# A change to a kernel

A Trainium2 kernel in Tile. Each change is traced through the code before it is run; then its result is given, and at the end why.

## The inputs

From the reference program:

~~~python
D_MODEL = 2048
BATCH = 1
SEQ = 256
DEPTH = 2
GRID_W = 64
MIX_WIDTH = D_MODEL
HALF = MIX_WIDTH // 2
HEAD_DIM = 128
NA_HEADS = HALF // HEAD_DIM
NA_WIN_ROWS_MAX = 8
NA_WIN_COLS = 16
HG_HEADS = HALF // HEAD_DIM
HG_EXPAND = 128
HG_FDIM = HG_HEADS * HG_EXPAND
HG_VDIM = HALF // HG_HEADS
HG_CHUNK = 64
POOL_WINDOWS = (2, 4, 8, 16)
POOL_GROUPS = len(POOL_WINDOWS)
POOL_GROUP_DIM = HALF // POOL_GROUPS
GQA_Q_HEADS = HALF // HEAD_DIM
GQA_KV_HEADS = 2
KV_W = GQA_KV_HEADS * HEAD_DIM
Q_BLOCK = 128
ROPE_THETA = 10000.0
FFN_HIDDEN = -(-8 * D_MODEL // (3 * 256)) * 256
AB_IN = 3 * HALF + 2 * HG_FDIM + HG_FDIM + 2 * HALF
CD_IN = HALF + HALF + 2 * KV_W
N_AB = (DEPTH + 1) // 2
N_CD = DEPTH // 2
DN_ALPHA = (2 * DEPTH) ** 0.25
DN_BETA = (8 * DEPTH) ** -0.25
LN_EPS = 1e-5
RMS_EPS = 1e-6
kernel_name = "hybrid_natten_hgrn2_pool_gqa_encoder"
_drawn_inputs = setup_inputs
def setup_inputs(seed: int = 0) -> dict:
    key = jax.random.key(seed)
    ks = jax.random.split(key, 19)
    n = jax.random.normal
    f32 = jnp.float32
    return {
        "x": n(ks[0], (BATCH, SEQ, D_MODEL), f32),
        "ab_w_in": n(ks[1], (N_AB, D_MODEL, AB_IN), f32) * D_MODEL ** -0.5,
        "ab_w_out": n(ks[2], (N_AB, MIX_WIDTH, D_MODEL), f32) * (MIX_WIDTH ** -0.5 * DN_BETA),
        "na_rpb": 0.1 * n(ks[3], (N_AB, NA_HEADS, 2 * NA_WIN_ROWS_MAX - 1, 2 * NA_WIN_COLS - 1), f32),
        "hg_lb_logits": 0.5 * n(ks[4], (N_AB, HG_FDIM), f32),
        "hg_norm_w": 1.0 + 0.1 * n(ks[5], (N_AB, HALF), f32),
        "cd_w_in": n(ks[6], (N_CD, D_MODEL, CD_IN), f32) * D_MODEL ** -0.5,
        "cd_w_out": n(ks[7], (N_CD, MIX_WIDTH, D_MODEL), f32) * (MIX_WIDTH ** -0.5 * DN_BETA),
        "pool_w": n(ks[8], (N_CD, POOL_GROUPS, POOL_GROUP_DIM, POOL_GROUP_DIM), f32) * POOL_GROUP_DIM ** -0.5,
        "pool_scale": 1.0 + 0.1 * n(ks[9], (N_CD, HALF), f32),
        "d_q_norm": 1.0 + 0.1 * n(ks[10], (N_CD, HEAD_DIM), f32),
        "d_k_norm": 1.0 + 0.1 * n(ks[11], (N_CD, HEAD_DIM), f32),
        "ln_mix_g": 1.0 + 0.1 * n(ks[12], (DEPTH, D_MODEL), f32),
        "ln_mix_b": 0.02 * n(ks[13], (DEPTH, D_MODEL), f32),
        "ffn_w_gate": n(ks[14], (DEPTH, D_MODEL, FFN_HIDDEN), f32) * D_MODEL ** -0.5,
        "ffn_w_up": n(ks[15], (DEPTH, D_MODEL, FFN_HIDDEN), f32) * D_MODEL ** -0.5,
        "ffn_w_down": n(ks[16], (DEPTH, FFN_HIDDEN, D_MODEL), f32) * (FFN_HIDDEN ** -0.5 * DN_BETA),
        "ln_ffn_g": 1.0 + 0.1 * n(ks[17], (DEPTH, D_MODEL), f32),
        "ln_ffn_b": 0.02 * n(ks[18], (DEPTH, D_MODEL), f32),
    }
def setup_inputs(seed=0):
    import zlib
    import numpy as np
    out = dict(_drawn_inputs(seed))
    spreads = {}
    factors = {'na_rpb': 8.0, 'hg_norm_w': 3.546, 'd_q_norm': 8.0, 'd_k_norm': 8.0, 'pool_scale': 2.727}
    for name, (base, spread) in spreads.items():
        noise = np.random.default_rng([zlib.crc32(name.encode()), seed]).standard_normal(out[name].shape)
        drawn = base * np.exp(spread * noise) if base else spread * noise
        out[name] = __import__('jax').numpy.asarray(drawn.astype(out[name].dtype))
    for name, factor in factors.items():
        out[name] = (out[name] * factor).astype(out[name].dtype)
    return out
~~~

## The kernel

This version passes the check below. Parts that the changes do not touch are left out, as marked.

~~~python
import math
from contextlib import ExitStack
import numpy as np
import concourse.bass as bass
import concourse.tile as tile
from concourse import mybir
from concourse._compat import with_exitstack
from concourse.masks import make_identity
F32 = mybir.dt.float32
F32R = mybir.dt.float32r
I32 = mybir.dt.int32
AF = mybir.ActivationFunctionType
ALU = mybir.AluOpType
PSUM = bass.MemoryType.PSUM
P = 128
T = 256
NT = T // P
D = 2048
KT = D // P
NCH = 512
HEADS = 8
HID = 5632
NHC = HID // NCH
GRID_W = 64
NA_COLS = 16
POOL_WINDOWS = (2, 4, 8, 16)
EDGE = max(POOL_WINDOWS) // 2
LEVELS = (1, 2, 4, 8, 16, 32, 64)
ALPHA = 4.0 ** 0.25
LN_EPS = 1e-5
RMS_EPS = 1e-6
QSCALE = 128 ** -0.5
FILL = -3.0e38
A_Q, A_K, A_V, H_Q, H_FF, H_FB, H_I, H_G = (8 * i for i in range(8))
def ab_plan():
    def chunk(kind, i):
        if kind in ("g", "v"):
            return [(H_G if kind == "g" else A_V) + 4 * i + a for a in range(4)]
        first, second = {"hgz": (H_FF, H_FB), "hgq": (H_Q, H_I), "qk": (A_Q, A_K)}[kind]
        return [first + 2 * i, first + 2 * i + 1, second + 2 * i, second + 2 * i + 1]
    return [((kind, i), chunk(kind, i)) for kind, i in AB_ORDER]
def cd_plan():
    return [
        ("kv", list(range(16, 20))),
        (("q", 0), list(range(8, 12))),
        (("c", 0), list(range(0, 4))),
        (("q", 1), list(range(12, 16))),
        (("c", 1), list(range(4, 8))),
    ]
AB_ORDER = (('hgz', 0), ('hgq', 0), ('hgz', 1), ('hgq', 1), ('g', 0), ('v', 0), ('qk', 0), ('qk', 1), ('hgz', 2), ('hgq', 2), ('hgz', 3), ('hgq', 3), ('v', 1), ('qk', 2), ('qk', 3), ('g', 1))
AB_OUT_GROUPS = (2, 0, 1, 3)
CD_OUT_GROUPS = (2, 0, 1, 3)
FIRST_STEP = 5
HELD = 6
FREE = 7
PHASES = ((0, 1, 2), (3, 4, 5, 6), (7, 8, 9, 10))
@with_exitstack
def trunk(ctx: ExitStack, tc: tile.TileContext, a, out):
    nc = tc.nc
    mult, add, sub = ALU.mult, ALU.add, ALU.subtract
    cp = ctx.enter_context(tc.tile_pool(name="cp", bufs=1))
    wp = ctx.enter_context(tc.tile_pool(name="wp", bufs=1))
    ap_ = ctx.enter_context(tc.tile_pool(name="acts", bufs=1))
    sm = ctx.enter_context(tc.tile_pool(name="sm", bufs=4))
    ps = ctx.enter_context(tc.tile_pool(name="ps", bufs=1, space=PSUM))
    mhalf = cp.tile([P, 32], F32, name="mhalf")[:, :8]
    nc.gpsimd.memset(mhalf, -0.5)
    ident = cp.tile([P, P], F32, name="ident")
    make_identity(nc, ident)
    def acc():
        return ps.tile([P, NCH], F32, tag="acc", name="acc", bufs=3)
    def trp():
        return ps.tile([P, NCH], F32, tag="tr", name="tr", bufs=2)
    def mxp():
        return ps.tile([P, NCH], F32, tag="mx", name="mx", bufs=3)
    def transpose(o, src, eye):
        return nc.tensor.transpose(o, src, eye)
    def split(hi, lo, src):
        nc.scalar.copy(hi, src)
        nc.vector.tensor_tensor(lo, src, hi.bitcast(F32), op=sub)
    pending = []
    rings = [(wp, 6)]
    turn = [0]
    def open_ring(pool, bufs):
        rings.append((pool, bufs))
        turn[0] = -12
    ahead = []
    held = [0]
    last_load = [None]
    first = [True]
    def load_half(src, between=()):
        behind = ahead if held[0] > 0 else ()
        held[0] -= 1
        slots = [r for r in rings for _ in range(r[1])]
        pool, bufs = rings[0] if turn[0] < 0 else slots[turn[0] * 3 % len(slots) if len(slots) % 3 else turn[0] % len(slots)]
        turn[0] += 1
        with tc.high_priority(offset=400):
            raw = wp.tile([P, 2, NCH], F32, tag="raw", name="raw", bufs=4)
            hi = pool.tile([P, 2, NCH], F32R, tag="whi", name="whi", bufs=bufs)
            lo = pool.tile([P, 2, NCH], F32R, tag="wlo", name="wlo", bufs=bufs)
            parts = 1 + len(between)
            n = 2 // parts
            for i in range(parts):
                if i:
                    between[i - 1]()
                s = slice(i * n, (i + 1) * n)
                load = nc.sync.dma_start(raw[:, s, :], src[:, s, :])
                if first[0]:
                    tc.keep_in_program_order(load)
                last_load[0] = load.ins
                with ExitStack() as order:
                    for ins in behind:
                        order.enter_context(tc.issue_after(ins))
                    split(hi[:, s, :], lo[:, s, :], raw[:, s, :])
        return hi, lo
    def mm_chunk(halves, lhs, outs, tok_major=False, after=None, before=None):
        n = len(halves)
        loaded = []
        def step():
            if next(pending[0], None) is None:
                pending.pop()
        def mms(i, tok, pin=False):
            hi, lo = loaded[i]
            k0 = halves[i][1]
            for kk in range(2):
                xh, xl = lhs(tok, k0 + kk)
                first = i == 0 and kk == 0
                last = i == n - 1 and kk == 1
                mm3(outs[tok], (xh, xl), (hi[:, kk, :], lo[:, kk, :]), first, last, pin)
        if tok_major:
            for i, (src, _) in enumerate(halves):
                if pending and i >= FREE:
                    held[0] = 1
                loaded.append(load_half(src))
            for tok in range(NT):
                for i in range(n):
                    if pending and i >= FIRST_STEP:
                        step()
                    mms(i, tok, True)
                    if pending and tok == 0:
                        held[0] = HELD
                while pending:
                    step()
                if after:
                    after(tok)
        else:
            for i, (src, _) in enumerate(halves):
                loaded.append(load_half(src, before(i) if before else ()))
                for tok in range(NT):
                    mms(i, tok)
            if after:
                for tok in range(NT):
                    after(tok)
    def rstd_of(var, n, scale=None, eps=LN_EPS):
        r = sm.tile([P, 8], F32, tag="rstd", name="rstd", bufs=6)
        if scale is None:
            nc.vector.tensor_scalar(r[:, :n], var, eps, None, op0=add)
        else:
            nc.vector.tensor_scalar(r[:, :n], var, scale, eps, op0=mult, op1=add)
        nc.gpsimd.tensor_tensor(r[:, :n], r[:, :n], mhalf[:, :n], op=ALU.pow)
        return r
    def new_xT():
        xh = [ap_.tile([P, KT, P], F32R, tag=f"xTh{t}", name=f"xTh{t}") for t in range(NT)]
        xl = [ap_.tile([P, KT, P], F32R, tag=f"xTl{t}", name=f"xTl{t}") for t in range(NT)]
        return xh, xl
    def new_yT():
        yh = ap_.tile([P, 4, T], F32R, tag="yTh", name="yTh", bufs=4)
        yl = ap_.tile([P, 4, T], F32R, tag="yTl", name="yTl", bufs=4)
        return yh, yl
    def x_lhs(xT):
        return lambda tok, k: (xT[0][tok][:, k, :], xT[1][tok][:, k, :])
    def y_lhs(groups):
        def f(tok, k):
            g = groups[k // 4]
            s = slice(tok * P, (tok + 1) * P)
            return g[0][:, k % 4, s], g[1][:, k % 4, s]
        return f
    def transpose4(src, hi, lo):
        t = trp()
        for k in range(4):
            transpose(t[:, k * P : (k + 1) * P], src[:, k * P : (k + 1) * P], ident)
        v = t.rearrange("p (k t) -> p k t", k=4)
        split(hi, lo, v)
    def split_tile(pool, shape, src, tag, bufs=1):
        hi = pool.tile(shape, F32R, tag=tag + "h", name=tag + "h", bufs=bufs)
        lo = pool.tile(shape, F32R, tag=tag + "l", name=tag + "l", bufs=bufs)
        if src is not None:
            split(hi, lo, src)
        return hi, lo
    def mm3(o, lhs, rhs, start, stop, pin=False):
        for n, (a, b) in enumerate(((1, 0), (0, 0), (0, 1))):
            ins = nc.tensor.matmul(o, lhs[a], rhs[b], start=start and n == 0, stop=stop and n == 2)
            if pin:
                tc.keep_in_program_order(ins)
    def at(pair, *ix):
        return pair[0][ix], pair[1][ix]
    def residual_tools(res, gam, bet, betT):
        stats = [sm.tile([P, 4, 6], F32, tag=f"st{t}", name=f"st{t}", bufs=1) for t in range(NT)]
        def evac(tok, n, psum, start, last):
            r = res[tok][:, n * NCH : (n + 1) * NCH]
            if start:
                nc.vector.scalar_tensor_tensor(r, r, ALPHA, psum, op0=mult, op1=add)
            else:
                nc.vector.tensor_tensor(r, r, psum, op=add)
            if last:
                nc.vector.bn_stats(stats[tok][:, n, :], r)
        def norm(tok, xT=None, out_rows=None):
            mv = sm.tile([P, 2], F32, tag="mv", name="mv", bufs=2)
            nc.vector.bn_aggr(mv, stats[tok])
            rstd = rstd_of(mv[:, 1:2], 1)
            def cols(j):
                s = slice(j * NCH, (j + 1) * NCH)
                return res[tok][:, s], gam[:, s], bet[:, s]
            def centre(j):
                r, g, _ = cols(j)
                return nc.vector.scalar_tensor_tensor(r, r, mv[:, 0:1], g, op0=sub, op1=mult)
            def scale(j):
                r, _, b = cols(j)
                return nc.vector.scalar_tensor_tensor(r, r, rstd[:, 0:1], b, op0=mult, op1=add)
            def store(j):
                nc.sync.dma_start(out_rows[tok * P : (tok + 1) * P, j * NCH : (j + 1) * NCH], cols(j)[0])
            if out_rows is None:
                for j in range(4):
                    dve = centre(j)
                for j in range(4):
                    r = cols(j)[0]
                    act = nc.scalar.activation(r, r, AF.Copy, scale=rstd[:, 0:1])
                ahead[:] = [dve.ins, act.ins]
                pending.append(flip(tok, xT))
            else:
                for j in (3, 0, 1):
                    tc.keep_in_program_order(centre(j))
                r, _, b = cols(3)
                nc.scalar.activation(r, r, AF.Copy, scale=rstd[:, 0:1])
                nc.gpsimd.tensor_tensor(r, r, b, op=add)
                for j in (0, 1, 2):
                    if j == 2:
                        tc.keep_in_program_order(centre(j))
                    tc.keep_in_program_order(scale(j))
                    store(j)
                store(3)
        def flip(tok, xT):
            for j in range(4):
                s = slice(j * NCH, (j + 1) * NCH)
                r = res[tok][:, s]
                with tc.high_priority(offset=1000):
# ... lines 247 to 249 left out
                    for part in range(2):
                        for k in range(4):
                            hi, lo = xT[0][tok][:, 4 * j + k, :], xT[1][tok][:, 4 * j + k, :]
                            tk, bk = t[:, k * P : (k + 1) * P], betT[:, 4 * j + k : 4 * j + k + 1]
                            if part == 0:
                                nc.scalar.activation(hi, tk, AF.Identity, bias=bk)
                            else:
                                nc.vector.scalar_tensor_tensor(lo, tk, bk, hi.bitcast(F32), op0=add, op1=sub)
                nc.gpsimd.tensor_tensor(r, r, bet[:, s], op=add)
                yield j
        return evac, norm
    def load_gb(pool, i, which):
        g = pool.tile([P, D], F32, tag="gam", name="gam", bufs=1)
        b = pool.tile([P, D], F32, tag="bet", name="bet", bufs=1)
        nc.sync.dma_start(g, a[f"ln_{which}_g"][i : i + 1, :].to_broadcast([P, D]))
        nc.sync.dma_start(b, a[f"ln_{which}_b"][i : i + 1, :].to_broadcast([P, D]))
        bT = pool.tile([P, 64], F32, tag="betT", name="betT", bufs=1)[:, :KT]
        nc.sync.dma_start(bT, a[f"ln_{which}_bT"][i])
        return g, b, bT
    def out_proj(w, order, groups, res, gb):
        evac, norm = residual_tools(res, *gb)
        lhs = y_lhs(groups)
        xT = new_xT()
        for n in range(4):
            outs = [acc() for _ in range(NT)]
            halves = [(w[n, 2 * g + i], 4 * g + 2 * i) for g in order for i in range(2)]
            def after(tok):
                with tc.high_priority(offset=1000 if n == 3 else 0):
                    evac(tok, n, outs[tok], True, True)
                    if n == 3:
                        norm(tok, xT)
            mm_chunk(halves, lhs, outs, tok_major=(n == 3), after=after)
        return xT
    def ffn(fp, layer, xT, res, gb, last):
        evac, norm = residual_tools(res, *gb)
        lhs = x_lhs(xT)
        new = None if last else new_xT
        nxt = [None]
        for pi, chunks in enumerate(PHASES):
            groups = {}
            for c in chunks:
                first = pi == 0 and c == 0
                gouts = [acc() for _ in range(NT)]
                sil = {}
                def silu(tok):
                    sil[tok] = fp.tile([P, NCH], F32, tag="sil", name="sil", bufs=3)
                    nc.scalar.activation(sil[tok], gouts[tok], AF.Silu)
                mm_chunk([(a[f"gate{layer}"][c, i], 2 * i) for i in range(8)], lhs, gouts, tok_major=first, after=silu)
                uouts = [acc() for _ in range(NT)]
                groups[c] = new_yT()
                def gated(tok):
                    nc.vector.tensor_tensor(sil[tok], sil[tok], uouts[tok], op=mult)
                    s = slice(tok * P, (tok + 1) * P)
                    transpose4(sil[tok], groups[c][0][:, :, s], groups[c][1][:, :, s])
                mm_chunk([(a[f"up{layer}"][c, i], 2 * i) for i in range(8)], lhs, uouts, after=gated)
            end = pi == len(PHASES) - 1
            if end and not last:
                nxt[0] = new_xT()
            gl = [groups[c] for c in chunks]
            for n in range(4):
                outs = [acc() for _ in range(NT)]
                halves = [(a[f"down{layer}"][n, 2 * c + i], 4 * ci + 2 * i) for ci, c in enumerate(chunks) for i in range(2)]
                def after(tok):
                    with tc.high_priority(offset=1000 if end and n == 3 else 0):
                        evac(tok, n, outs[tok], pi == 0, end)
                        if end and n == 3:
                            norm(tok, nxt[0], out if last else None)
                mm_chunk(halves, y_lhs(gl), outs, tok_major=(end and n == 3), after=after)
        return nxt[0]
    def attend(pool, probs, v_of):
        pts = []
        for p in probs:
            t = trp().rearrange("p (k q) -> p k q", k=NT)
            for kt in range(NT):
                for qt in range(NT):
                    transpose(t[:, kt, qt * P : (qt + 1) * P], p[:, qt, kt * P : (kt + 1) * P], ident)
            pts.append(split_tile(pool, [P, NT, T], t, "pt", 2))
        o = mxp().rearrange("p (h q) -> p h q", h=2)
        for h, pt in enumerate(pts):
            for kt in range(NT):
                mm3(o[:, h, :], v_of(h, kt), at(pt, slice(None), kt), kt == 0, kt == NT - 1)
        return o
    def exp_rows(pool, src, nm):
        e = pool.tile([P, NT, T], F32, tag="e", name="e", bufs=2)
        z = sm.tile([P, NT], F32, tag="z", name="z")
        for qt in range(NT):
            nc.scalar.activation(e[:, qt, :], src[:, qt, :], AF.Exp, bias=nm[:, qt : qt + 1], accum_out=z[:, qt : qt + 1])
        rz = sm.tile([P, NT], F32, tag="rz", name="rz")
        nc.vector.reciprocal(rz, z)
        for qt in range(NT):
            nc.vector.tensor_scalar(e[:, qt, :], e[:, qt, :], rz[:, qt : qt + 1], None, op0=mult)
        return e
    def ab_mixer(mp, xT, yT):
        def load_x(i):
            if i % 2:
                return ()
            x0 = mp.tile([P, NT, 4, P], F32, tag=("nat", "nat", "att", "obn")[i // 2], name="x0", bufs=2 - i // 4)
            s = slice(2 * i, 2 * i + 4)
            def part(tok):
                with tc.high_priority(offset=400):
                    tc.keep_in_program_order(nc.sync.dma_start(x0[:, tok], a["xT"][tok, :, s, :]))
                    split(xT[0][tok][:, s, :], xT[1][tok][:, s, :], x0[:, tok])
# ... lines 352 to 356 left out
        masks = mp.tile([P, len(LEVELS) + 1, P], I32, name="masks", bufs=1)
        colmask = mp.tile([P, GRID_W], F32, name="colmask", bufs=1)
        normw = mp.tile([P, HEADS * P], F32, name="normw", bufs=1)
        lg, ex, rs, lbp, lb, om = (sm.tile([P, HEADS], F32, name=n, bufs=1) for n in ("lg", "ex", "rs", "lbp", "lb", "om"))
        def constants_in():
            first[0] = False
            with tc.issue_after(last_load[0]):
                nc.sync.dma_start(lg, a["lb_logits"])
                nc.sync.dma_start(masks, a["level_masks"])
                nc.sync.dma_start(normw, a["hg_norm_w"][0:1, :].to_broadcast([P, HEADS * P]))
                nc.sync.dma_start(colmask, a["col_mask"])
            nc.vector.tensor_tensor(ex, lg, lg, op=sub)
            nc.scalar.activation(ex, ex, AF.Exp)
            nc.vector.reciprocal(rs, ex)
            nc.vector.tensor_tensor(lbp, ex, rs, op=mult)
            nc.vector.tensor_tensor(lb, lbp, lbp, op=sub)
            nc.vector.tensor_scalar(om, lb, -1.0, 1.0, op0=mult, op1=add)
        lhs = x_lhs(xT)
        obn, hg, vn = {}, {}, {}
        def pair(tag, bufs=2):
            return mp.tile([P, 2, T], F32, tag=tag, name=tag, bufs=bufs)
        def nat(outs, scale=None):
            t = mp.tile([P, NT, NCH], F32, tag="nat", name="nat", bufs=2)
            for tok in range(NT):
                if scale is None:
                    nc.scalar.copy(t[:, tok, :], outs[tok])
                else:
                    nc.scalar.activation(t[:, tok, :256], outs[tok][:, :256], AF.Copy, scale=scale)
                    nc.scalar.copy(t[:, tok, 256:], outs[tok][:, 256:])
            return t
        def pairT(t, col):
            q = trp().rearrange("p (h t) -> p h t", h=2)
            for h in range(2):
                for tok in range(NT):
                    transpose(
                        q[:, h, tok * P : (tok + 1) * P], t[:, tok, col + h * P : col + (h + 1) * P], ident
                    )
            return q
# ... lines 395 to 409 left out
        def hgq(i, outs):
            st = hg.pop(i)
            Pf, Pb, kf, kb = st["Pf"], st["Pb"], st["kf"], st["kb"]
            t = mp.tile([P, NT, 256], F32, tag="nat", name="natq", bufs=2)
            v = mp.tile([P, NT, 256], F32, tag="hv", name="hv", bufs=1)
# ... lines 415 to 425 left out
            att = mp.tile([P, 2, 4, P], F32, tag="att", name="att", bufs=1)
            def scores(kk, qq, cross):
                m = mxp().rearrange("p (g t) -> p g t", g=4)
                for h in range(2):
# ... lines 430 to 439 left out
            def mask(l):
                return masks[:, l : l + 1, :].to_broadcast([P, 4, P])
            for l, m in enumerate(LEVELS + (P,)):
                def cut(x, which):
                    return x.rearrange("p h (b w m) -> p (h b) w m", w=2, m=m)[:, :, which, :]
# ... lines 445 to 458 left out
                    def total(x, which, e):
                        return cut(x, which)[:, :, e : e + 1].to_broadcast([P, g, m])
# ... lines 461 to 478 left out
            ss = sm.tile([P, 4], F32, tag="ss", name="ss")
            j = mp.tile([P, P], F32, tag="junk", name="junk", bufs=1)
# ... lines 481 to 485 left out
            if i % 2 == 0:
                obn[i // 2] = mp.tile([P, NT, NCH], F32, tag="obn", name="obn", bufs=1)
# ... lines 488 to 501 left out
        def gate(j, outs):
            for tok in range(NT):
                sg = mp.tile([P, NCH], F32, tag="gsg", name="gsg", bufs=1)
                nc.scalar.activation(sg, outs[tok], AF.Sigmoid)
                nc.vector.tensor_tensor(sg, sg, outs[tok], op=mult)
                nc.vector.tensor_tensor(sg, sg, obn[j][:, tok, :], op=mult)
                s = slice(tok * P, (tok + 1) * P)
                transpose4(sg, yT[2 + j][0][:, :, s], yT[2 + j][1][:, :, s])
        def vals(j, outs):
            vn[j] = split_tile(mp, [P, NT, NCH], None, "av")
            for tok in range(NT):
                split(vn[j][0][:, tok, :], vn[j][1][:, tok, :], outs[tok])
        def natten(i, outs):
# ... lines 515 to 518 left out
            for h in range(2):
                bias = mp.tile([P, NT, T], F32, tag="bias", name="bias", bufs=2)
# ... lines 521 to 529 left out
            for h in range(2):
                bias = biases[h]
                s_ps = mxp().rearrange("p (q k) -> p q k", q=NT)
                for qt in range(NT):
                    q = at(qT, slice(None), h, slice(qt * P, (qt + 1) * P))
                    mm3(s_ps[:, qt, :], q, at(kT, slice(None), h), True, True)
                mx = sm.tile([P, NT], F32, tag="mx", name="mx")
                for qt in range(NT):
                    nc.vector.tensor_tensor_reduce(
# ... lines 539 to 542 left out
                        scalar=FILL,
                        op0=add,
                        op1=ALU.max,
                        accum_out=mx[:, qt : qt + 1],
                    )
                nm = sm.tile([P, NT], F32, tag="nm", name="nm")
                nc.vector.tensor_scalar(nm, mx, -1.0, None, op0=mult)
                probs.append(exp_rows(mp, bias, nm))
            col = [((2 * i + h) % 4) * P for h in range(2)]
            o = attend(mp, probs, lambda h, kt: at(vn[i // 2], slice(None), kt, slice(col[h], col[h] + P)))
            g, k0 = i // 2, 2 * (i % 2)
            split(yT[g][0][:, k0 : k0 + 2, :], yT[g][1][:, k0 : k0 + 2, :], o)
        do = {"hgz": hgz, "hgq": hgq, "g": gate, "v": vals, "qk": natten}
        for c, ((kind, i), _) in enumerate(ab_plan()):
            outs = [acc() for _ in range(NT)]
            mm_chunk([(a["ab_in"][c, n], 2 * n) for n in range(8)], lhs, outs, before=load_x if c == 0 else None)
            if c == 0:
                constants_in()
            do[kind](i, outs)
    def cd_mixer(mp, xT, yT):
        cc = mp.tile([P, NT, P], F32, name="cc", bufs=1)
        sn = mp.tile([P, NT, P], F32, name="sn", bufs=1)
        nc.sync.dma_start(cc, a["rope_cos"])
        nc.sync.dma_start(sn, a["rope_sin"])
        nw = {}
        for n in ("q", "k"):
            nw[n] = mp.tile([P, P], F32, name=f"nw{n}", bufs=1)
            nc.sync.dma_start(nw[n], a[f"d_{n}_norm"][0:1, :].to_broadcast([P, P]))
        nc.vector.tensor_scalar(nw["q"], nw["q"], QSCALE, None, op0=mult)
        pscale = mp.tile([P, 64], F32, name="pscale", bufs=1)[:, :8]
        nc.sync.dma_start(pscale, a["pool_scale"])
        rcount = mp.tile([P, 4, 2, EDGE], F32, name="rcount", bufs=1)
        nc.sync.dma_start(rcount, a["rcount"])
        band = mp.tile([P, 4, NT, T], F32R, name="band", bufs=1)
        for g in range(0, 4, 2):
            s = slice(g, g + 2)
            raw = wp.tile([P, 2, NT, T], F32, tag="raw", name="braw", bufs=4)
            nc.sync.dma_start(raw, a["band"][:, s])
            nc.scalar.copy(band[:, s], raw)
        lhs = x_lhs(xT)
        st = {}
        def normed(src, nh, w, tok):
            ss = sm.tile([P, 4], F32, tag="ss", name="ss")
            j = mp.tile([P, P], F32, tag="junk", name="junk", bufs=1)
# ... lines 587 to 589 left out
            x = mp.tile([P, 4, P], F32, tag="rx", name="rx", bufs=2)
            for h in range(nh):
                nc.vector.scalar_tensor_tensor(x[:, h, :], src[:, h, :], rstd[:, h : h + 1], w, op0=mult, op1=mult)
            y = mp.tile([P, 4, P], F32, tag="ry", name="ry", bufs=1)
# ... lines 594 to 606 left out
        def kv(outs):
            v = split_tile(mp, [P, NT, 256], None, "dv")
            t = trp().rearrange("p (h t) -> p h t", h=2)
            for tok in range(NT):
                split(v[0][:, tok, :], v[1][:, tok, :], outs[tok][:, 256:])
                x = normed(outs[tok][:, :256].rearrange("p (h d) -> p h d", d=P), 2, nw["k"], tok)
                for h in range(2):
                    transpose(t[:, h, tok * P : (tok + 1) * P], x[:, h, :], ident)
            st["v"], st["kT"] = v, split_tile(mp, [P, 2, T], t, "dkT")
        def q(j, outs):
# ... lines 617 to 624 left out
            for hp in range(2):
                probs = []
                for h in range(2):
# ... lines 628 to 631 left out
                    nm = sm.tile([P, NT], F32, tag="nm", name="nm")
# ... lines 633 to 636 left out
        def pool(j, outs):
            c = split_tile(mp, [P, NT, NCH], None, "cn")
            for tok in range(NT):
                split(c[0][:, tok, :], c[1][:, tok, :], outs[tok])
            for gg in range(2):
                g = 2 * j + gg
                pw = mp.tile([P, 2, T], F32, tag="pw", name="pw", bufs=2)
                nc.sync.dma_start(pw, a["pool_w"][:, g])
                pt_ps = mxp().rearrange("p (c t) -> p c t", c=2)
                for ct in range(2):
                    col = gg * 256 + ct * P
                    for tt in range(NT):
                        for e in (1, 0):
                            nc.tensor.matmul(
                                pt_ps[:, ct, :],
                                c[e][:, tt, col : col + P],
                                band[:, g, tt, :],
                                start=(tt == 0 and e == 1),
                                stop=(tt == NT - 1 and e == 0),
                            )
                pt = mp.tile([P, 2, T], F32, tag="ppt", name="ppt", bufs=1)
                nc.vector.tensor_copy(pt, pt_ps)
                for e, s in ((0, slice(0, EDGE)), (1, slice(T - EDGE, T))):
                    nc.vector.tensor_tensor(
                        pt[:, :, s], pt[:, :, s], rcount[:, g : g + 1, e, :].to_broadcast([P, 2, EDGE]), op=mult
                    )
                y_ps = mxp().rearrange("p (c t) -> p c t", c=2)
                for dt in range(2):
                    for ct in range(2):
                        w = pw[:, ct, dt * P : (dt + 1) * P]
                        nc.tensor.matmul(y_ps[:, dt, :], w, pt[:, ct, :], start=(ct == 0), stop=(ct == 1))
                for dt in range(2):
                    k = 2 * gg + dt
                    sc = pscale[:, 2 * g + dt : 2 * g + dt + 1]
                    hi, lo = yT[j][0][:, k, :], yT[j][1][:, k, :]
                    nc.scalar.activation(hi, y_ps[:, dt, :], AF.Identity, scale=sc)
                    nc.vector.scalar_tensor_tensor(lo, y_ps[:, dt, :], sc, hi.bitcast(F32), op0=mult, op1=sub)
        for c, (kind, _) in enumerate(cd_plan()):
            outs = [acc() for _ in range(NT)]
            mm_chunk([(a["cd_in"][c, n], 2 * n) for n in range(8)], lhs, outs, tok_major=(c == 0))
            if kind == "kv":
                kv(outs)
            elif kind[0] == "q":
                q(kind[1], outs)
            else:
                pool(kind[1], outs)
    xT = new_xT()
    yT = [new_yT() for _ in range(4)]
    with tc.tile_pool(name="ab", bufs=1) as mp:
        ab_mixer(mp, xT, yT)
    rp = ctx.enter_context(tc.tile_pool(name="res", bufs=1))
    res = [rp.tile([P, D], F32, name=f"res{t}") for t in range(NT)]
    for tok in range(NT):
        nc.sync.dma_start(res[tok], a["x"][tok * P : (tok + 1) * P, :])
    open_ring(ctx.enter_context(tc.tile_pool(name="wx", bufs=1)), 2)
    with tc.tile_pool(name="f0", bufs=1) as fp:
        open_ring(fp, 3)
        xT = out_proj(a["ab_out"], AB_OUT_GROUPS, yT, res, load_gb(fp, 0, "mix"))
        xT = ffn(fp, 0, xT, res, load_gb(fp, 0, "ffn"), False)
    rings.pop()
    yT = [new_yT() for _ in range(4)]
    with tc.tile_pool(name="cd", bufs=1) as mp:
        cd_mixer(mp, xT, yT)
    with tc.tile_pool(name="f1", bufs=1) as fp:
        open_ring(fp, 3)
        xT = out_proj(a["cd_out"], CD_OUT_GROUPS, yT, res, load_gb(fp, 1, "mix"))
        ffn(fp, 1, xT, res, load_gb(fp, 1, "ffn"), True)
def constants():
    i = np.arange(P)
    x = i[:, None] ^ i[None, :]
    masks = np.stack([(x >= m) & (x < 2 * m) for m in LEVELS] + [x == 0], axis=1).astype(np.int32)
    col = np.arange(GRID_W)
    start = np.clip(col - NA_COLS // 2, 0, GRID_W - NA_COLS)
    inside = (col[None, :] >= start[:, None]) & (col[None, :] < start[:, None] + NA_COLS)
    colmask = np.tile(np.where(inside, 0.0, FILL), (2, 1)).astype(np.float32)
    pos = np.arange(T)
    band = np.zeros((4, T, T), np.float32)
    rcount = np.ones((4, T), np.float32)
    for g, w in enumerate(POOL_WINDOWS):
        lo, hi = np.clip(pos - w // 2, 0, T), np.clip(pos + w // 2, 0, T)
        for t in range(T):
            n = hi[t] - lo[t]
            band[g, lo[t] : hi[t], t] = 1.0 if n < w else 1.0 / w
            band[g, t, t] -= n if n < w else 1.0
            if n < w:
                rcount[g, t] = np.float32(1.0) / np.float32(n)
    rcount = np.stack([rcount[:, :EDGE], rcount[:, -EDGE:]], axis=1)
    band = band.reshape(4, NT, P, T).transpose(2, 0, 1, 3)
    nf = P // 4
    inv = (np.float32(10000.0) ** (-np.arange(nf, dtype=np.float32) / np.float32(nf))).astype(np.float32)
    row, c = (pos // GRID_W).astype(np.float32), (pos % GRID_W).astype(np.float32)
    ang = np.concatenate([row[:, None] * inv, c[:, None] * inv], axis=-1)
    cos, sin = np.cos(ang), np.sin(ang)
    cc = np.repeat(cos, 2, axis=-1)
    sn = np.stack([-sin, sin], axis=-1).reshape(T, P)
    lay = lambda t: t.reshape(NT, P, P).transpose(1, 0, 2)
    return {
        "level_masks": masks,
        "col_mask": colmask,
        "band": band,
        "rcount": np.tile(rcount, (P, 1, 1, 1)),
        "rope_cos": lay(cc),
        "rope_sin": lay(sn),
    }
def pieces(w, blocks=None):
    k, n = w.shape
    if blocks is None:
        v = w.reshape(k // 256, 2, P, n // NCH, NCH).transpose(3, 0, 2, 1, 4)
    else:
        v = w.reshape(k // 256, 2, P, n // P, P)[:, :, :, blocks, :]
        v = v.reshape(k // 256, 2, P, n // NCH, NCH).transpose(3, 0, 2, 1, 4)
    return np.ascontiguousarray(v)
def layout(i):
    f = {k: np.asarray(v) for k, v in i.items()}
    x = f["x"][0]
    col = np.arange(GRID_W)
    shift = np.clip(col[None, :] - col[:, None] + NA_COLS - 1, 0, 2 * NA_COLS - 2)
    rel = f["na_rpb"][0][:, 4:11]
    m = {
        "x": x,
        "xT": x.T.reshape(KT, P, NT, P).transpose(2, 1, 0, 3),
        "ab_in": pieces(f["ab_w_in"][0], [b for _, bl in ab_plan() for b in bl]),
        "ab_out": pieces(f["ab_w_out"][0]),
        "na_bias": rel[:, :, shift].transpose(0, 2, 1, 3),
        "lb_logits": f["hg_lb_logits"].reshape(HEADS, P).T,
        "hg_norm_w": f["hg_norm_w"],
        "cd_in": pieces(f["cd_w_in"][0], [b for _, bl in cd_plan() for b in bl]),
        "cd_out": pieces(f["cd_w_out"][0]),
        "pool_w": f["pool_w"][0].reshape(4, 2, P, 256).transpose(2, 0, 1, 3),
        "pool_scale": f["pool_scale"].reshape(8, P).T,
        "d_q_norm": f["d_q_norm"],
        "d_k_norm": f["d_k_norm"],
        "ln_mix_g": f["ln_mix_g"],
        "ln_mix_b": f["ln_mix_b"],
        "ln_ffn_g": f["ln_ffn_g"],
        "ln_ffn_b": f["ln_ffn_b"],
        "ln_mix_bT": f["ln_mix_b"].reshape(2, KT, P).transpose(0, 2, 1),
        "ln_ffn_bT": f["ln_ffn_b"].reshape(2, KT, P).transpose(0, 2, 1),
    }
    for l in range(2):
        m[f"gate{l}"] = pieces(f["ffn_w_gate"][l])
        m[f"up{l}"] = pieces(f["ffn_w_up"][l])
        m[f"down{l}"] = pieces(f["ffn_w_down"][l])
    m.update(constants())
    return {f"in_{k}": np.ascontiguousarray(v) for k, v in m.items()}
def build(nc, arrays):
    args = {}
    for name, v in arrays.items():
        t = nc.dram_tensor(name, v.shape, mybir.dt.from_np(v.dtype), kind="ExternalInput")
        args[name[3:]] = t.ap()
    out = nc.dram_tensor("out", (T, D), F32, kind="ExternalOutput").ap()
    with tile.TileContext(nc, schedule_with_timeline_sim=True) as tc:
        trunk(tc, args, out)
def kernel(**inputs):
    import concourse.bacc as bacc
    from concourse.bass_utils import run_bass_kernel_spmd
    arrays = layout(inputs)
    nc = bacc.Bacc("TRN2", target_bir_lowering=False, num_devices=1, dynamic_dma_scratch_size=1024)
    build(nc, arrays)
    r = run_bass_kernel_spmd(nc, [arrays], core_ids=[0])
    return r.results[0]["out"].reshape(1, T, D)
~~~

## The check

Each version is built for the chip and then run in the instruction-level simulator with its race detector on. The run must end, and the outputs must be finite and agree with the reference within bounds. A version can fail by a data race, a semaphore race, a deadlock, NaN or inf, wrong values, a read of memory that it has not written, or a refusal by the build. The simulator fills memory that was never written with NaN and refuses most reads of bytes that still belong to an earlier tile. Tile gives a tile its slot at its first write; tiles of one tag take their slots in the order in which the code first writes them, while other ready work may be reordered; a deadlock over slots is found when the kernel is built. The race detector takes semaphore waits and drains, with what follows from them, as order. Queue order serves between TensorE's matmuls and transposes, except in the row-tile case below; on another engine it does not order a compute instruction's write after an earlier compute instruction's read, whatever the distance. It also counts as data races, when nothing orders them, two engines on one PSUM bank and 32-partition quadrant, reads included; two matmuls from different row tiles of one tiling mode into one bank and quadrant; and two Pool instructions in which different Q7 cores both read or both write the same 16 partitions, the cores being counted from each operand's start partition. A wait on an engine's compute instruction covers its earlier compute instructions. Most reads of SBUF or PSUM bytes last written under another tensor's name are refused, padding included.

## Change 1, to the kernel above

~~~diff
--- before.py
+++ after.py
@@ -54,6 +54,8 @@
 HELD = 6
 FREE = 7
 PHASES = ((0, 1, 2), (3, 4, 5, 6), (7, 8, 9, 10))
+PAIRS = (0, 1, 5, 2, 3, 6, 4, 7)
+SEVEN = (5, 6, 7)
 @with_exitstack
 def trunk(ctx: ExitStack, tc: tile.TileContext, a, out):
     nc = tc.nc
@@ -62,24 +64,35 @@
     wp = ctx.enter_context(tc.tile_pool(name="wp", bufs=1))
     ap_ = ctx.enter_context(tc.tile_pool(name="acts", bufs=1))
     sm = ctx.enter_context(tc.tile_pool(name="sm", bufs=4))
-    ps = ctx.enter_context(tc.tile_pool(name="ps", bufs=1, space=PSUM))
+    banks = {}
+    def open_banks(kind):
+        if banks:
+            banks["stack"].close()
+        stack = ctx.enter_context(ExitStack())
+        pool = stack.enter_context(tc.tile_pool(name="ps", bufs=1, space=PSUM, reuse_waits="tile"))
+        banks.update(stack=stack, pool=pool, kind=kind, side=0)
+    def bank(tag, bufs):
+        return banks["pool"].tile([P, NCH], F32, tag=tag, name=tag, bufs=bufs)
+    def side_bank(other=False):
+        return bank("ab"[banks["side"] ^ other] + "side", 4)
+    open_banks("uses")
     mhalf = cp.tile([P, 32], F32, name="mhalf")[:, :8]
     nc.gpsimd.memset(mhalf, -0.5)
     ident = cp.tile([P, P], F32, name="ident")
     make_identity(nc, ident)
     def acc():
-        return ps.tile([P, NCH], F32, tag="acc", name="acc", bufs=3)
+        return bank("acc", 3) if banks["kind"] == "uses" else side_bank()
     def trp():
-        return ps.tile([P, NCH], F32, tag="tr", name="tr", bufs=2)
+        return bank("tr", 2) if banks["kind"] == "uses" else side_bank(True)
     def mxp():
-        return ps.tile([P, NCH], F32, tag="mx", name="mx", bufs=3)
+        return bank("mx", 3)
     def transpose(o, src, eye):
         return nc.tensor.transpose(o, src, eye)
     def split(hi, lo, src):
         nc.scalar.copy(hi, src)
         nc.vector.tensor_tensor(lo, src, hi.bitcast(F32), op=sub)
     pending = []
-    rings = [(wp, 6)]
+    rings = [(wp, 4)]
     turn = [0]
     def open_ring(pool, bufs):
         rings.append((pool, bufs))
@@ -113,6 +126,8 @@
                         order.enter_context(tc.issue_after(ins))
                     split(hi[:, s, :], lo[:, s, :], raw[:, s, :])
         return hi, lo
+    def two(k):
+        return k, k + 1
     def mm_chunk(halves, lhs, outs, tok_major=False, after=None, before=None):
         n = len(halves)
         loaded = []
@@ -121,9 +136,8 @@
                 pending.pop()
         def mms(i, tok, pin=False):
             hi, lo = loaded[i]
-            k0 = halves[i][1]
             for kk in range(2):
-                xh, xl = lhs(tok, k0 + kk)
+                xh, xl = lhs(tok, halves[i][1][kk])
                 first = i == 0 and kk == 0
                 last = i == n - 1 and kk == 1
                 mm3(outs[tok], (xh, xl), (hi[:, kk, :], lo[:, kk, :]), first, last, pin)
@@ -272,7 +286,7 @@
         xT = new_xT()
         for n in range(4):
             outs = [acc() for _ in range(NT)]
-            halves = [(w[n, 2 * g + i], 4 * g + 2 * i) for g in order for i in range(2)]
+            halves = [(w[n, 2 * g + i], two(4 * g + 2 * i)) for g in order for i in range(2)]
             def after(tok):
                 with tc.high_priority(offset=1000 if n == 3 else 0):
                     evac(tok, n, outs[tok], True, True)
@@ -280,42 +294,140 @@
                         norm(tok, xT)
             mm_chunk(halves, lhs, outs, tok_major=(n == 3), after=after)
         return xT
-    def ffn(fp, layer, xT, res, gb, last):
-        evac, norm = residual_tools(res, *gb)
+    def forms_of(sp, xT):
+        n = len(SEVEN)
+        k = [slice(2 * SEVEN[0] + e, 2 * SEVEN[0] + 2 * n, 2) for e in range(2)]
+        xs = sp.tile([P, NT, 2 * n, P], F32, tag="rs", name="xs", bufs=1)
+        for t in range(NT):
+            s = slice(2 * SEVEN[0], 2 * SEVEN[0] + 2 * n)
+            nc.vector.tensor_tensor(xs[:, t], xT[0][t][:, s, :].bitcast(F32), xT[1][t][:, s, :].bitcast(F32), op=add)
+        x11, x12, x21, x22 = (xs[:, t, e : 2 * n : 2, :] for t in range(2) for e in range(2))
+        fs = sp.tile([P, 4, n, P], F32, tag="z", name="fs", bufs=1)
+        e, f, g, h = (fs[:, i] for i in range(4))
+        nc.vector.tensor_tensor(e, x22, x21, op=sub)
+        nc.vector.tensor_tensor(f, e, x11, op=add)
+        nc.vector.tensor_tensor(g, x11, x21, op=sub)
+        nc.vector.tensor_tensor(h, x12, f, op=sub)
+        hi, lo = split_tile(sp, [P, 4, n, P], fs, "fm")
+        out = []
+        for i in range(n):
+            k1, k2 = 2 * SEVEN[i], 2 * SEVEN[i] + 1
+            x = lambda t, k: (xT[0][t][:, k, :], xT[1][t][:, k, :])
+            e, f, g, h = (at((hi, lo), slice(None), j, i) for j in range(4))
+            out.append({"11": x(0, k1), "12": x(0, k2), "22": x(1, k2), "e": e, "f": f, "g": g, "h": h})
+        return dict(zip(SEVEN, out))
+    def load_seven(sp, src):
+        with tc.high_priority(offset=400):
+            raw = sp.tile([P, 4, NCH], F32, tag="rs", name="rs", bufs=1)
+            hi = sp.tile([P, 7, NCH], F32R, tag="sh", name="sh", bufs=2)
+            lo = sp.tile([P, 7, NCH], F32R, tag="sl", name="sl", bufs=2)
+            z = sp.tile([P, 4, NCH], F32, tag="z", name="z", bufs=1)
+            last_load[0] = nc.sync.dma_start(raw, src).ins
+            nc.scalar.copy(hi[:, :3], raw[:, :3])
+            nc.vector.tensor_tensor(z[:, :2], raw[:, 0:3:2], raw[:, 3:4].to_broadcast([P, 2, NCH]), op=add)
+            nc.vector.tensor_tensor(z[:, 2], z[:, 0], raw[:, 2], op=add)
+            nc.vector.tensor_tensor(z[:, 3], z[:, 2], raw[:, 1], op=add)
+            nc.vector.tensor_tensor(lo[:, :3], raw[:, :3], hi[:, :3].bitcast(F32), op=sub)
+            split(hi[:, 3:], lo[:, 3:], z)
+        return lambda i: (hi[:, i, :], lo[:, i, :])
+    SEVEN_ORDER = ((0, "11", "p1"), (5, "f", "p6"), (3, "e", "p5"), (4, "g", "p7"), (1, "12", "c11"), (2, "h", "c12"), (6, "22", "c21"))
+    def unit(sp, w, lhs, forms, yT):
+        b = {n: side_bank() for n in ("c11", "c21", "c12", "c22")}
+        begun = set()
+        def product(name, x, wt, last):
+            mm3(b[name], x, wt, name not in begun, last)
+            begun.add(name)
+        sevens = [p for p in PAIRS if p in SEVEN]
+        plain = [p for p in PAIRS if p not in SEVEN]
+        for p in PAIRS:
+            if p in SEVEN:
+                if p == sevens[0]:
+                    b.update((n, side_bank(True)) for n in ("p1", "p6", "p5", "p7"))
+                wt = load_seven(sp, w[p])
+                for i, x, name in SEVEN_ORDER:
+                    product(name, forms[p][x], wt(i), p == sevens[-1])
+            else:
+                for n, ks in ((0, (2 * p, 2 * p + 1)), (1, (2 * p + 1, 2 * p))):
+                    hi, lo = load_half(w[p][:, 2 * n : 2 * n + 2])
+                    for tok in range(NT):
+                        for kk in range(2):
+                            name = f"c{tok + 1}{n + 1}"
+                            product(name, lhs(tok, ks[kk]), (hi[:, kk, :], lo[:, kk, :]), name == "c22" and p == plain[-1] and kk == 1)
+        with tc.high_priority(offset=1000):
+            g0, w_, v, x = (sp.tile([P, NCH], F32, tag=n, name=n, bufs=1) for n in ("g0", "g1", "u0", "u1"))
+            nc.scalar.copy(g0, b["p1"])
+            nc.vector.tensor_tensor(w_, g0, b["p6"], op=sub)
+            nc.vector.tensor_tensor(v, w_, b["p5"], op=add)
+            nc.vector.tensor_tensor(w_, w_, b["p7"], op=add)
+            nc.vector.tensor_tensor(x, w_, b["p5"], op=add)
+            nc.vector.tensor_tensor(g0, g0, b["c11"], op=add)
+            nc.scalar.activation(g0, g0, AF.Silu)
+            nc.vector.tensor_tensor(v, b["c12"], v, op=sub)
+            nc.vector.tensor_tensor(w_, w_, b["c21"], op=add)
+            nc.scalar.activation(w_, w_, AF.Silu)
+            nc.vector.tensor_tensor(x, b["c22"], x, op=sub)
+            banks["side"] ^= 1
+            for tok, (g, u) in enumerate(((g0, v), (w_, x))):
+                nc.vector.tensor_tensor(g, g, u, op=mult)
+                s = slice(tok * P, (tok + 1) * P)
+                transpose4(g, yT[0][:, :, s], yT[1][:, :, s])
+    def ffn(layer, xT, res, mix_pool, close_mix, last):
         lhs = x_lhs(xT)
-        new = None if last else new_xT
-        nxt = [None]
+        w = a[f"gu{layer}"]
+        def whole(c, pool, first):
+            gouts = [acc() for _ in range(NT)]
+            sil = {}
+            def silu(tok):
+                sil[tok] = pool.tile([P, NCH], F32, tag="sil", name="sil", bufs=3)
+                nc.scalar.activation(sil[tok], gouts[tok], AF.Silu)
+            mm_chunk([(w[c, i][:, :2], (2 * i, 2 * i + 1)) for i in range(8)], lhs, gouts, tok_major=first, after=silu)
+            uouts = [acc() for _ in range(NT)]
+            y = new_yT()
+            def gated(tok):
+                nc.vector.tensor_tensor(sil[tok], sil[tok], uouts[tok], op=mult)
+                s = slice(tok * P, (tok + 1) * P)
+                transpose4(sil[tok], y[0][:, :, s], y[1][:, :, s])
+            mm_chunk([(w[c, i][:, 2:], (2 * i + 1, 2 * i)) for i in range(8)], lhs, uouts, after=gated)
+            return y
+        groups = {0: whole(0, mix_pool, True)}
+        close_mix()
+        stack = ExitStack()
+        sp = later_pool(stack, f"s{layer}")
+        open_banks("sides")
+        with tc.high_priority(offset=2000):
+            forms = forms_of(sp, xT)
+        nxt = None
         for pi, chunks in enumerate(PHASES):
-            groups = {}
+            end = pi == len(PHASES) - 1
             for c in chunks:
-                first = pi == 0 and c == 0
-                gouts = [acc() for _ in range(NT)]
-                sil = {}
-                def silu(tok):
-                    sil[tok] = fp.tile([P, NCH], F32, tag="sil", name="sil", bufs=3)
-                    nc.scalar.activation(sil[tok], gouts[tok], AF.Silu)
-                mm_chunk([(a[f"gate{layer}"][c, i], 2 * i) for i in range(8)], lhs, gouts, tok_major=first, after=silu)
-                uouts = [acc() for _ in range(NT)]
-                groups[c] = new_yT()
-                def gated(tok):
-                    nc.vector.tensor_tensor(sil[tok], sil[tok], uouts[tok], op=mult)
-                    s = slice(tok * P, (tok + 1) * P)
-                    transpose4(sil[tok], groups[c][0][:, :, s], groups[c][1][:, :, s])
-                mm_chunk([(a[f"up{layer}"][c, i], 2 * i) for i in range(8)], lhs, uouts, after=gated)
-            end = pi == len(PHASES) - 1
-            if end and not last:
-                nxt[0] = new_xT()
+                if c not in groups:
+                    groups[c] = new_yT()
+                    unit(sp, w[c], lhs, forms, groups[c])
             gl = [groups[c] for c in chunks]
+            if end:
+                stack.close()
+                open_banks("uses")
+                open_ring(later_pool(stack, f"er{layer}"), 7)
+                fp = later_pool(stack, f"e{layer}")
+                gb = load_gb(fp, layer, "ffn")
+                nxt = None if last else new_xT()
+                evac, norm = residual_tools(res, *gb)
+            else:
+                evac, _ = residual_tools(res, None, None, None)
             for n in range(4):
                 outs = [acc() for _ in range(NT)]
-                halves = [(a[f"down{layer}"][n, 2 * c + i], 4 * ci + 2 * i) for ci, c in enumerate(chunks) for i in range(2)]
+                halves = [(a[f"down{layer}"][n, 2 * c + i], two(4 * ci + 2 * i)) for ci, c in enumerate(chunks) for i in range(2)]
                 def after(tok):
                     with tc.high_priority(offset=1000 if end and n == 3 else 0):
                         evac(tok, n, outs[tok], pi == 0, end)
                         if end and n == 3:
-                            norm(tok, nxt[0], out if last else None)
+                            norm(tok, nxt, out if last else None)
                 mm_chunk(halves, y_lhs(gl), outs, tok_major=(end and n == 3), after=after)
-        return nxt[0]
+            if not end:
+                banks["side"] ^= 1
+        rings.pop()
+        stack.close()
+        return nxt
     def attend(pool, probs, v_of):
         pts = []
         for p in probs:
@@ -555,7 +667,7 @@
         do = {"hgz": hgz, "hgq": hgq, "g": gate, "v": vals, "qk": natten}
         for c, ((kind, i), _) in enumerate(ab_plan()):
             outs = [acc() for _ in range(NT)]
-            mm_chunk([(a["ab_in"][c, n], 2 * n) for n in range(8)], lhs, outs, before=load_x if c == 0 else None)
+            mm_chunk([(a["ab_in"][c, n], two(2 * n)) for n in range(8)], lhs, outs, before=load_x if c == 0 else None)
             if c == 0:
                 constants_in()
             do[kind](i, outs)
@@ -673,7 +785,7 @@
                     nc.vector.scalar_tensor_tensor(lo, y_ps[:, dt, :], sc, hi.bitcast(F32), op0=mult, op1=sub)
         for c, (kind, _) in enumerate(cd_plan()):
             outs = [acc() for _ in range(NT)]
-            mm_chunk([(a["cd_in"][c, n], 2 * n) for n in range(8)], lhs, outs, tok_major=(c == 0))
+            mm_chunk([(a["cd_in"][c, n], two(2 * n)) for n in range(8)], lhs, outs, tok_major=(c == 0))
             if kind == "kv":
                 kv(outs)
             elif kind[0] == "q":
@@ -682,25 +794,34 @@
                 pool(kind[1], outs)
     xT = new_xT()
     yT = [new_yT() for _ in range(4)]
-    with tc.tile_pool(name="ab", bufs=1) as mp:
-        ab_mixer(mp, xT, yT)
+    with tc.tile_pool(name="wab", bufs=1) as wab:
+        rings.append((wab, 2))
+        with tc.tile_pool(name="ab", bufs=1) as mp:
+            ab_mixer(mp, xT, yT)
+    rings.pop()
     rp = ctx.enter_context(tc.tile_pool(name="res", bufs=1))
     res = [rp.tile([P, D], F32, name=f"res{t}") for t in range(NT)]
     for tok in range(NT):
         nc.sync.dma_start(res[tok], a["x"][tok * P : (tok + 1) * P, :])
-    open_ring(ctx.enter_context(tc.tile_pool(name="wx", bufs=1)), 2)
-    with tc.tile_pool(name="f0", bufs=1) as fp:
-        open_ring(fp, 3)
-        xT = out_proj(a["ab_out"], AB_OUT_GROUPS, yT, res, load_gb(fp, 0, "mix"))
-        xT = ffn(fp, 0, xT, res, load_gb(fp, 0, "ffn"), False)
+    def later_pool(stack, name):
+        return stack.enter_context(tc.tile_pool(name=name, bufs=1, reuse_waits="tile"))
+    def layer_end(i, w, groups, yT, last):
+        stack = ExitStack()
+        open_ring(later_pool(stack, f"fr{i}"), 7)
+        fp = later_pool(stack, f"f{i}")
+        def close():
+            rings.pop()
+            stack.close()
+        xT = out_proj(w, groups, yT, res, load_gb(fp, i, "mix"))
+        return ffn(i, xT, res, fp, close, last)
+    xT = layer_end(0, a["ab_out"], AB_OUT_GROUPS, yT, False)
+    yT = [new_yT() for _ in range(4)]
+    with tc.tile_pool(name="wcd", bufs=1, reuse_waits="tile") as wcd:
+        rings.append((wcd, 4))
+        with tc.tile_pool(name="cd", bufs=1, reuse_waits="tile") as mp:
+            cd_mixer(mp, xT, yT)
     rings.pop()
-    yT = [new_yT() for _ in range(4)]
-    with tc.tile_pool(name="cd", bufs=1) as mp:
-        cd_mixer(mp, xT, yT)
-    with tc.tile_pool(name="f1", bufs=1) as fp:
-        open_ring(fp, 3)
-        xT = out_proj(a["cd_out"], CD_OUT_GROUPS, yT, res, load_gb(fp, 1, "mix"))
-        ffn(fp, 1, xT, res, load_gb(fp, 1, "ffn"), True)
+    layer_end(1, a["cd_out"], CD_OUT_GROUPS, yT, True)
 def constants():
     i = np.arange(P)
     x = i[:, None] ^ i[None, :]
@@ -746,6 +867,9 @@
         v = w.reshape(k // 256, 2, P, n // P, P)[:, :, :, blocks, :]
         v = v.reshape(k // 256, 2, P, n // NCH, NCH).transpose(3, 0, 2, 1, 4)
     return np.ascontiguousarray(v)
+def pairs(gate, up):
+    g, u = (w.reshape(KT // 2, 2, P, w.shape[1] // NCH, NCH).transpose(3, 0, 2, 1, 4) for w in (gate, up))
+    return np.ascontiguousarray(np.concatenate([g, u[:, :, :, ::-1]], axis=3))
 def layout(i):
     f = {k: np.asarray(v) for k, v in i.items()}
     x = f["x"][0]
@@ -774,8 +898,7 @@
         "ln_ffn_bT": f["ln_ffn_b"].reshape(2, KT, P).transpose(0, 2, 1),
     }
     for l in range(2):
-        m[f"gate{l}"] = pieces(f["ffn_w_gate"][l])
-        m[f"up{l}"] = pieces(f["ffn_w_up"][l])
+        m[f"gu{l}"] = pairs(f["ffn_w_gate"][l], f["ffn_w_up"][l])
         m[f"down{l}"] = pieces(f["ffn_w_down"][l])
     m.update(constants())
     return {f"in_{k}": np.ascontiguousarray(v) for k, v in m.items()}
~~~

### Trace

1. Inventory, in diff order.
- `PAIRS`/`SEVEN`: constants, pairs 5, 6, 7 take the seven-product form.
- PSUM: `ps` becomes a reopenable pool, either `acc` 3, `tr` 2, `mx` 3 or `aside` 4, `bside` 4.
- Ring: `wp` drops from 6 slots to 4.
- `mm_chunk`: `halves[i][1]` is now a pair of k indices.
- `forms_of`, `load_seven`, `unit`: new tags `rs`, `z`, `fm*`, `sh`, `sl`, `g0`, `g1`, `u0`, `u1`.
- `ffn`: chunk 0 whole, the others by `unit`; pools `s`, `er`, `e`.
- Tail: `wab` 2, `fr` 7, `wcd` 4 slots.
- Host: `pairs` builds `gu`.

2. Host layout. `reshape(8, 2, P, 11, 512).transpose(3, 0, 2, 1, 4)` gives (11, 8, 128, 2, 512), and the concatenation makes axis 3 the order g1, g2, u2, u1. `whole` reads `[:, 2:]` with `(2 * i + 1, 2 * i)`, so u2 meets k2 and u1 meets k1. The plain arm of `unit` uses the same order. Every other caller passes `two(...)`. Indices agree.

3. Algebra. Is the seven-product form exact?
- The weights are g1, g2, u2, then z0 = g1+u1, z1 = u2+u1, z2 = g1+u1+u2, z3 = g1+g2+u1+u2.
- e = x22−x21, f = e+x11, g = x11−x21, h = x12−f.
- Products: p1 = x11·g1, p6 = f·z2, p5 = e·z0, p7 = g·z1; c11 gains x12·g2, c12 gains h·u2, c21 gains x22·z3.
- Gate 0: p1 + x12·g2, correct.
- Up 0: c12 − (p1−p6+p5). p6−p5−p1 = x11·u1 + f·u2; adding h·u2 gives x11·u1 + x12·u2, correct.
- Gate 1: p1−p6+p7+x22·z3 reduces to x21·g1 + x22·g2, correct.
- Up 1: p6−p5−p1−p7 = x21·u1 + x22·u2, correct, so c22 needs no seven product.

4. Accumulation flags. `begun` gives start to the first matmul of each bank. `plain[-1]` is 4, so c22 stops at pair 4, n=1, tok 1, kk=1. The rest stop at pair 7, the last of `PAIRS`. Each accumulator has a whole bank, so no start clears another's written-bits; the Trainium skill's PSUM page limits that clearing to one bank.

5. Bank slots, by hand. Unit 1: side 0, so c11, c21, c12, c22 fill `aside` in that write order (tok 0 then 1 at n=0, then n=1). At pair 5, p1, p6, p5, p7 fill `bside`, the order of `SEVEN_ORDER`. After the flip, `trp()` draws from `aside`, where the c banks have just been read. Unit 2 puts c on `bside` and, at pair 5, p on `aside` behind two transposes. Down draws `acc` from the last p side, and `banks["side"] ^= 1` then sends p to the side that down used. Does any slot wait on later work? Each request follows the readers that free its predecessors; none does.

6. Operand rules in the tail. `tensor_tensor(w_, g0, b["p6"])` and its fellows each have at most one PSUM input, as VectorE requires. `g0` is written by `nc.scalar.copy` before use; `v`, `w_` and `x` are written before being read. No Pool instruction touches PSUM.

7. `forms_of`. `xs` sums hi and lo over k 10..15 for both tokens, after `whole` has stepped every pending flip. The views 0::2 and 1::2 give [P, 3, P]. `fs` is filled in all four slots before the split. `xs` and `fs` are 6144 bytes in tags of 8192; their first writes precede `load_seven`'s. `fm` operands are written as F32R by ACT and DVE. Every byte has a writer.

8. `load_seven`. `hi[:, :3]`, `lo[:, :3]` and `[3:]` cover all seven. `raw[:, 0:3:2]` with a broadcast of index 3 gives z0 and z1. `rs` and `z` have one slot each, and their readers come earlier in the code than the next writer.

9. Weight rings. `out_proj`: 11 slots, turn −12 to 12 over three chunks. At n=3, `turn * 3 % 11` gives 3, 6, 9, 1, 4, 7, 10, 2: three in `wp` (limit 4), five in `fr` (limit 7). `whole`'s gate gives 5, 8, 0, 3, 6, 9, 1, 4: again three and five. After `rings.pop()` everything is in `wp`, four slots, and units consume each half at once. The `er` phase repeats the first count.

10. `cd` ring, the tightest: turn is 20, eight slots, `turn * 3 % 8` gives 4, 7, 2, 5, 0, 3, 6, 1. That is four in `wp` and four in `wcd`, exactly the eight that the tok-major chunk holds before its first matmul. They wait on the previous down's matmuls, of which the n=3 ones are pinned earlier. Fits, with no spare.

11. Late reads. Layer 0's flip for tok 1 reads `bet` and `betT` of `e0` after its pool has closed. `wcd` covers 32 KiB from the base, while `e0` starts at 57344 bytes behind `er0`, so the eight loads that the flip's matmuls wait for do not need those bytes. By the printed allocations, the early `cd` tiles (through `band`, about 11.5 KiB) also end below `e0`. No cycle shows; part of `flip` is left out.

12. Space in the `s` pool, in bytes. cp 640; wp 49152; acts 65536; res 16384: 131712. s: rs 8192, sh 28672, sl 28672, z 8192, fm 12288, four tiles 8192: 94208. Together 225920 of 229376 (224 KiB). With the 1024 scratch, about 2,300 remain for `sm`. Its printed tags at a 32-byte grain: rstd 192, six of 32, ss 128, mx/nm/z/rz 512, st 192, mv 64, total 1280. About 1 KiB is left; `hgz` and other left-out lines may hold more tiles. The other phases: `fr`+`f` totals 211840, as before, and ab and cd have the same ring bytes as before.

13. Remaining. `residual_tools(res, None, None, None)` creates stats that are never written or read, so they claim no slot. `stack` is reused after `close()`, which ExitStack permits. `rings.pop()` balances each push. Precision: sums of up to four terms, split hi/lo with the same three products; growth is small.

14. Weighing. No fault was found. The riskiest new accesses are the c and p banks on alternating sides, closed by `banks["side"] ^= 1` placed before the transposes. The residual risks are the space margin of about 1 KiB and slot cycles around reopened pools. The forecast is a pass.

Verdict before the run: it passes the check (chance of passing: 77 in 100).

### Result

The version passed the check. It also gave the right result on a Trainium2 chip.

## Why change 1 passed

A near version deadlocked:

~~~text
DeadlockException: Deadlock detected!
Tile whi_9895 (needed by I-9898, InstTensorCopy from kernel.py::92) is waiting for a slot of tag 'whi' (without tag= or offset=, a tile's tag is its name) of pool 'wp' (bufs=4); all of that tag's slots are held by whi_9871, whi_9877, whi_9883, whi_9889.
Tile raw_9906 (needed by I-9909, InstDMACopy from kernel.py::120) is waiting for a slot of tag 'raw' (without tag= or offset=, a tile's tag is its name) of pool 'wp' (bufs=4); all of that tag's slots are held by braw_9862, braw_9865, raw_9894, raw_9900.
If the tiles on a line above must be live at the same time, raise bufs= for their tag or give some of them another tag.
[cut]
~~~

From that version to this one:

~~~diff
--- before.py
+++ after.py
@@ -393,5 +393,5 @@
         close_mix()
         stack = ExitStack()
-        sp = stack.enter_context(tc.tile_pool(name=f"s{layer}", bufs=1))
+        sp = later_pool(stack, f"s{layer}")
         open_banks("sides")
         with tc.high_priority(offset=2000):
@@ -408,6 +408,6 @@
                 stack.close()
                 open_banks("uses")
-                fp = stack.enter_context(tc.tile_pool(name=f"e{layer}", bufs=1))
-                open_ring(fp, 7)
+                open_ring(later_pool(stack, f"er{layer}"), 7)
+                fp = later_pool(stack, f"e{layer}")
                 gb = load_gb(fp, layer, "ffn")
                 nxt = None if last else new_xT()
@@ -804,8 +804,10 @@
     for tok in range(NT):
         nc.sync.dma_start(res[tok], a["x"][tok * P : (tok + 1) * P, :])
+    def later_pool(stack, name):
+        return stack.enter_context(tc.tile_pool(name=name, bufs=1, reuse_waits="tile"))
     def layer_end(i, w, groups, yT, last):
         stack = ExitStack()
-        fp = stack.enter_context(tc.tile_pool(name=f"f{i}", bufs=1))
-        open_ring(fp, 7)
+        open_ring(later_pool(stack, f"fr{i}"), 7)
+        fp = later_pool(stack, f"f{i}")
         def close():
             rings.pop()
@@ -815,7 +817,7 @@
     xT = layer_end(0, a["ab_out"], AB_OUT_GROUPS, yT, False)
     yT = [new_yT() for _ in range(4)]
-    with tc.tile_pool(name="wcd", bufs=1) as wcd:
-        open_ring(wcd, 4)
-        with tc.tile_pool(name="cd", bufs=1) as mp:
+    with tc.tile_pool(name="wcd", bufs=1, reuse_waits="tile") as wcd:
+        rings.append((wcd, 4))
+        with tc.tile_pool(name="cd", bufs=1, reuse_waits="tile") as mp:
             cd_mixer(mp, xT, yT)
     rings.pop()
~~~

The easiest place to break is the first `cd` chunk, which is token-major: eight halves load before its first matmul, and a slot frees only after the matmuls of both tokens, pinned by `tc.keep_in_program_order`. In this version `rings.append((wcd, 4))` leaves the turn at 20 (−12 plus 32 loads). `turn[0] * 3 % 8` then gives 4, 7, 2, 5, 0, 3, 6, 1: four halves in `wp`, four in `wcd`.

The near version had `open_ring(wcd, 4)`, which sets `turn[0] = -12`. With a negative turn `load_half` takes `rings[0]`, so all eight ask for `wp`, which has four slots. The message shows it: `whi_9871`, `whi_9877`, `whi_9883` and `whi_9889` hold them, evenly spaced loads, and `whi_9895` is the fifth. The fifth waits on matmuls that come behind its own use, a cycle that follows from the code.

`raw_9906` is a later load stuck behind it. `braw_9862` and `braw_9865` still hold `raw` slots, so their copies into `band` had not run; likely the `cd` pool there, lacking `reuse_waits="tile"`, waited on its predecessor's tiles. Neither edit alone was run.

The trace in hindsight. The forecast was right. Step 10 decided the ring's part of it: turn 20, eight slots, four halves in each pool, though it did not name `rings.append` against `open_ring` as the line that keeps the turn. Step 11 rested partly on the left-out part of `flip`, and step 12 on left-out lines that may allocate more tiles. The pass settles both doubts for this build: the space fits and no slot cycle remains. Step 14 ranked the alternating banks as riskiest and kept slot cycles as a residual risk; the near version failed over slots.

To carry over. When a change opens or appends a weight ring before a token-major chunk, carry the turn counter through and count the halves each pool must hold before the first matmul against its `bufs`. A helper that also resets the counter can send all of them to one pool.
